# A change to a kernel

A Trainium2 kernel in Tile. Each change is traced through the code before it is run; then its result is given, and at the end why.

## The inputs

From the reference program:

~~~python
D_MODEL = 1024
BATCH = 1
SEQ = 1024
DEPTH = 1
GRID_W = 64
HEAD_DIM = 64
D_MIX = D_MODEL
A_HEADS = 8
A_KV_HEADS = 2
B_HEADS = 8
A_WIDTH = A_HEADS * HEAD_DIM
A_KV_WIDTH = A_KV_HEADS * HEAD_DIM
B_WIDTH = B_HEADS * HEAD_DIM
SPLITS = (A_WIDTH, A_KV_WIDTH, A_KV_WIDTH, A_WIDTH, B_WIDTH, B_WIDTH, B_WIDTH, B_WIDTH)
D_IN = sum(SPLITS)
Q_BLOCK = 128
AXIS_DIM = HEAD_DIM // 2
ROPE_PAIRS = AXIS_DIM // 2
ROPE_THETA = 10000.0
NA_KH = 8
NA_KW = 16
NA_COL_BLOCK = 16
NA_BAND = NA_COL_BLOCK + NA_KW
EPS = 1e-6
kernel_name = "hymba_gqa_axialrope_natten_encoder"
_drawn_inputs = setup_inputs
def setup_inputs(seed: int = 0) -> dict:
    key = jax.random.key(seed)
    ks = jax.random.split(key, 9)
    x = jax.random.normal(ks[0], (BATCH, SEQ, D_MODEL), jnp.float32)
    norm_gain = 1.0 + 0.02 * jax.random.normal(ks[1], (DEPTH, D_MODEL), jnp.float32)
    w_in = jax.random.normal(ks[2], (DEPTH, D_MODEL, D_IN), jnp.float32) * D_MODEL ** -0.5
    q_norm_a = 1.0 + 0.02 * jax.random.normal(ks[3], (DEPTH, HEAD_DIM), jnp.float32)
    k_norm_a = 1.0 + 0.02 * jax.random.normal(ks[4], (DEPTH, HEAD_DIM), jnp.float32)
    na_rpb = 0.02 * jax.random.normal(ks[5], (DEPTH, B_HEADS, 2 * NA_KH - 1, 2 * NA_KW - 1), jnp.float32)
    w_out = jax.random.normal(ks[6], (DEPTH, D_MIX, D_MODEL), jnp.float32) * D_MIX ** -0.5
    final_norm_gain = 1.0 + 0.02 * jax.random.normal(ks[7], (D_MODEL,), jnp.float32)
    return {"x": x, "norm_gain": norm_gain, "w_in": w_in, "q_norm_a": q_norm_a,
            "k_norm_a": k_norm_a, "na_rpb": na_rpb, "w_out": w_out,
            "final_norm_gain": final_norm_gain}
def setup_inputs(seed=0):
    import zlib
    import numpy as np
    out = dict(_drawn_inputs(seed))
    spreads = {}
    factors = {'norm_gain': 8.0,
     'q_norm_a': 8.0,
     'k_norm_a': 8.0,
     'na_rpb': 34.614,
     'final_norm_gain': 8.194}
    for name, (base, spread) in spreads.items():
        noise = np.random.default_rng([zlib.crc32(name.encode()), seed]).standard_normal(out[name].shape)
        drawn = base * np.exp(spread * noise) if base else spread * noise
        out[name] = __import__('jax').numpy.asarray(drawn.astype(out[name].dtype))
    for name, factor in factors.items():
        out[name] = (out[name] * factor).astype(out[name].dtype)
    return out
~~~

## The kernel

This version passes the check below. Parts that the changes do not touch are left out, as marked.

~~~python
from contextlib import ExitStack
import numpy as np
import concourse.bass as bass
import concourse.tile as tile
from concourse import mybir
from concourse._compat import with_exitstack
F32 = mybir.dt.float32
F16 = mybir.dt.float16
BF16 = mybir.dt.bfloat16
AF = mybir.ActivationFunctionType
OP = mybir.AluOpType
AX = mybir.AxisListType
PSUM = bass.MemoryType.PSUM
DRAM = bass.MemoryType.DRAM
P = 128
KC = 8
NU = 8
GC = 256
NH = 8
D = 64
NEG = -1.0e38
EPS = 1e-6
LN_P = 14.0 * float(np.log(2.0))
KVA, QA, QB, KB, VB, GA, GB = 0, 1, 3, 5, 7, 11, 9
ROW0 = [min(max(r - 4, 0), 8) for r in range(16)]
@with_exitstack
def kernel_body(ctx: ExitStack, tc: tile.TileContext, x: bass.AP, w: bass.AP, wo: bass.AP,
                              gain_in: bass.AP, gain_out: bass.AP, qk_gain: bass.AP, rpb: bass.AP,
                              rope: bass.AP, colmask: bass.AP, headmask: bass.AP, out: bass.AP):
    nc = tc.nc
    act, dve, pool, pe, sp = nc.scalar, nc.vector, nc.gpsimd, nc.tensor, nc.sync
    const = ctx.enter_context(tc.tile_pool(name="const", bufs=1))
    big = ctx.enter_context(tc.tile_pool(name="big", bufs=1))
# ... lines 34 to 45 stand in the diff
    ps_p = ctx.enter_context(tc.tile_pool(name="ps_p", bufs=2, space=PSUM))
    dram = ctx.enter_context(tc.tile_pool(name="dram", bufs=1, space=DRAM))
    def dap(t, off, ap):
        return bass.AP(tensor=t.tensor, offset=t.offset + off, ap=ap)
    def rows_of(t, u, width, off, n):
        R, j = divmod(u, 4)
        return dap(t, (R * 512 + j * 16) * width + off, [[64 * width, 8], [width, 16], [1, n]])
    ones = const.tile([P, P], F32, name="ones")
    pool.memset(ones, 1.0)
    expo = const.tile([P, 2 * NU], F32, name="expo")
    pool.memset(expo[:, :NU], -0.5)
    pool.memset(expo[:, NU:], 0.5)
    mh = expo[:, :NU]
    gain = const.tile([P, 1024], F32, tag="gain", name="gain_i")
    sp.dma_start(gain, dap(gain_in, 0, [[0, P], [1, 1024]]))
    qkg = const.tile([P, 4, D], F32, name="qkg")
    pool.dma_start(qkg, dap(qk_gain, 0, [[0, P], [D, 4], [1, D]]))
    hm = const.tile([P, 2], F32, name="hm")
    pool.dma_start(hm, headmask)
    raw = {}
    def load_w(g):
        t = wraw.tile([P, KC, GC], F32, tag="raw", name=f"raw{g}")
        src = w[g] if g < 13 else wo[g - 13]
        pool.dma_start(t, src)
        raw[g] = t
    load_w(0)
    load_w(1)
    sm = const.tile([P, 96], F32, name="sm")
    S_, RC, EC = 0, 17, 34
    GX, GXI, GQ, GK, SCA = 51, 52, 53, 54, 55
    SCB, NSB, FB, VF = 56, 58, 60, 62
    G2 = 70
    def col(i, n=1):
        return sm[:, i:i + n]
    dve.tensor_reduce(out=col(GXI), in_=gain, axis=AX.X, op=OP.max, apply_absolute_value=True)
    dve.tensor_scalar(col(GXI), col(GXI), 1e-30, 2.0 ** -10, op0=OP.max, op1=OP.mult)
    dve.reciprocal(col(GX), col(GXI))
    dve.tensor_scalar(gain, gain, col(GX), None, op0=OP.mult)
    for k, dst in ((0, GQ), (2, GK)):
        dve.tensor_reduce(out=col(dst), in_=qkg[:, k, :], axis=AX.X, op=OP.max, apply_absolute_value=True)
        dve.tensor_scalar(col(dst), col(dst), 1e-30, 2.0 ** -12, op0=OP.max, op1=OP.mult)
    dve.tensor_tensor(col(SCA), col(GQ), col(GK), op=OP.mult)
    dve.tensor_scalar(col(SCA), col(SCA), 0.125, None, op0=OP.mult)
    for dst in (GQ, GK):
        dve.reciprocal(col(dst), col(dst))
    for k in range(4):
        dve.tensor_scalar(qkg[:, k, :], qkg[:, k, :], col(GQ if k < 2 else GK), None, op0=OP.mult)
    tabs = stb.tile([P, 4, NU, D], F32, tag="klo", name="tabs")
    for k in range(4):
        pool.dma_start(tabs[:, k], rope[k % 2])
    for k in range(4):
# ... lines 97 to 105 stand in the diff
        pool.tensor_tensor(t1[:, 1:], t1[:, :1], mh[:, :1], op=OP.pow)
        dve.scalar_tensor_tensor(xt, xt, t1[:, 1:], gain, op0=OP.mult, op1=OP.mult)
        act.activation(hl[:, 0], xt, AF.Copy)
        dve.tensor_tensor(hl[:, 1], xt, hl[:, 0], op=OP.subtract)
        for i in range(2):
            sp.dma_start_transpose(hT[i][:, :, u * P:(u + 1) * P], hl[:, i])
# ... lines 112 to 123 stand in the diff
        pt = ps_p.tile([P, 512], F32, tag="pj", name=f"pss{g}")
        pe.matmul(pt[:, :1], ones, ss, start=True, stop=True)
        dve.tensor_scalar(ss, pt[:, :1], 2.0 ** -28, 1e-30, op0=OP.mult, op1=OP.add)
        pool.tensor_tensor(col(S_ + g), ss, mh[:, :1], op=OP.pow)
        act.activation(hi, rr, AF.Copy, scale=col(S_ + g))
        dve.scalar_tensor_tensor(lo, rr, col(S_ + g), hi, op0=OP.mult, op1=OP.subtract)
# ... lines 130 to 136 stand in the diff
            dve.tensor_tensor(t, col(RC + QB + hh), col(RC + KB + hh), op=OP.mult)
            dve.tensor_scalar(t, t, 2.0 ** 28 / 8, None, op0=OP.mult)
            dve.tensor_scalar(col(NSB + hh), t, -1.0, None, op0=OP.mult)
        dve.reciprocal(col(FB, 2), col(SCB, 2))
    def proj(g, u, dst):
        hi, lo = wp[g]
        n = 0
        for k in range(KC):
            for a, b in ((0, hi), (0, lo), (1, hi)):
                pe.matmul(dst, hT[a][:, k, u * P:(u + 1) * P], b[:, k], start=n == 0, stop=n == 23)
                n += 1
    def proj_pair(g, up):
        pt = ps_p.tile([P, 2, GC], F32, tag="pj", name=f"pj{g}_{up}")
        for i in range(2):
            proj(g, 2 * up + i, pt[:, i])
        return pt
    qTa = [st8.tile([P, 4, 1024], F16, tag="st8", name=f"qTa{i}") for i in range(2)]
    kTa = b6.tile([P, 3, 1024], F16, tag="b6", name="kTa")
    va = b6.tile([P, NU, 2, 2, D], F16, tag="b6", name="va")
    mixA = [mixp.tile([P, 512], F32, tag=f"mA{u}", name=f"mA{u}") for u in range(NU)]
    def split_q(stage, i, src_hi, q32, swap, nh):
        a, b = (D, 0) if swap else (0, D)
        return stage[:, i, :, a:a + D], stage[:, i, :, b:b + D]
    def norm_rope(g, up, src, nh, kq):
        n = 2 * nh
        s3 = src.rearrange("p a (h d) -> p a h d", d=D)
        sq = f2.tile([P, 2, nh, D], F32, tag="f2", name=f"sq{g}_{up}")
        act.activation(sq, s3, AF.Square)
        t = tiny.tile([P, 2, NU], F32, tag="t8", name=f"nt{g}_{up}")
        dve.tensor_reduce(out=t[:, 0, :n], in_=sq.rearrange("p a h d -> p (a h) d"), axis=AX.X, op=OP.add)
        dve.tensor_scalar(t[:, 0, :n], t[:, 0, :n], 1.0 / D, col(EC + g), op0=OP.mult, op1=OP.add)
        pool.tensor_tensor(t[:, 1, :n], t[:, 0, :n], mh[:, :n], op=OP.pow)
        qn = f2.tile([P, 2, nh, D], F32, tag="f2", name=f"qn{g}_{up}")
        rs = t[:, 1, :n].rearrange("p (a h) -> p a h", a=2)[:, :, :, None].to_broadcast([P, 2, nh, D])
        dve.tensor_tensor(qn, s3, rs, op=OP.mult)
        C = tabs[:, 2 * kq, 2 * up:2 * up + 2, None, :].to_broadcast([P, 2, nh, D])
        Sn = tabs[:, 2 * kq + 1, 2 * up:2 * up + 2, None, :].to_broadcast([P, 2, nh, D])
        t2 = f2.tile([P, 2, nh, D], F32, tag="f2", name=f"t2{g}_{up}")
        for a, b in ((0, 32), (32, 0)):
            pool.tensor_tensor(t2[:, :, :, a:a + 32], qn[:, :, :, b:b + 32], Sn[:, :, :, a:a + 32], op=OP.mult)
        pool.tensor_tensor(qn, qn, C, op=OP.mult)
        pool.tensor_tensor(qn, qn, t2, op=OP.add)
        return qn
    def eps_c2(g):
        t = col(EC + g)
        dve.reciprocal(t, col(RC + g))
        dve.tensor_tensor(t, t, t, op=OP.mult)
        dve.tensor_scalar(t, t, EPS, None, op0=OP.mult)
    def do_qa(hh, up):
        g = QA + hh
        pt = proj_pair(g, up)
        q = norm_rope(g, up, pt, 4, 0)
        stg = f2.tile([P, 2, 4, P], F16, tag="f2", name=f"qs{g}_{up}")
        a, b = (0, D) if hh == 0 else (D, 0)
        act.activation(stg[:, :, :, a:a + D], q, AF.Copy)
        dve.tensor_tensor(stg[:, :, :, b:b + D], q, stg[:, :, :, a:a + D], op=OP.subtract)
        for i in range(2):
            u = 2 * up + i
            sp.dma_start_transpose(qTa[hh][:, :, u * P:(u + 1) * P], stg[:, i].rearrange("p a b -> p (a b)"))
    def do_kva(up):
        pt = proj_pair(KVA, up)
        k = norm_rope(KVA, up, pt[:, :, :P], 2, 1)
        stg = f2.tile([P, 2, 3, P], F16, tag="f2", name=f"ks_{up}")
        act.activation(stg[:, :, :2, :D], k, AF.Copy)
        act.activation(stg[:, :, :2, D:], k, AF.Copy)
        dve.tensor_tensor(stg[:, :, 2, :].rearrange("p a (h d) -> p a h d", d=D), k, stg[:, :, :2, :D], op=OP.subtract)
        for i in range(2):
            u = 2 * up + i
            sp.dma_start_transpose(kTa[:, :, u * P:(u + 1) * P], stg[:, i].rearrange("p a b -> p (a b)"))
        vs = pt[:, :, P:].rearrange("p a (h d) -> p a h d", d=D)
        act.activation(va[:, 2 * up:2 * up + 2, :, 0, :], vs, AF.Copy, scale=2.0 ** -14)
        for i in range(2):
            dve.scalar_tensor_tensor(va[:, 2 * up + i, :, 1, :], vs[:, i], 2.0 ** -14, va[:, 2 * up + i, :, 0, :],
                                     op0=OP.mult, op1=OP.subtract)
    qTb = [stb.tile([P, 4, 1024], F16, tag=f"qTb{i}", name=f"qTb{i}") for i in range(2)]
    khh = stb.tile([P, NH, 1024], F16, tag="khh", name="khh")
    klo = None
    def do_qb(hh, up):
        pt = proj_pair(QB + hh, up)
        stg = f2.tile([P, 2, 2, 2, 2, D], F16, tag="f2", name=f"qbs{hh}_{up}")
        p4 = pt.rearrange("p a (h e d) -> p a h e d", e=2, d=D)
        for e in range(2):
            act.activation(stg[:, :, :, e, e, :], p4[:, :, :, e, :], AF.Copy, scale=2.0 ** -14)
            for i in range(2):
                dve.scalar_tensor_tensor(stg[:, i, :, e, 1 - e, :], p4[:, i, :, e, :], 2.0 ** -14,
                                         stg[:, i, :, e, e, :], op0=OP.mult, op1=OP.subtract)
# ... lines 223 to 228 stand in the diff
        n = 0
        for k in range(KC):
            for a, b in ((0, hi), (1, hi), (0, lo)):
# ... lines 232 to 245 stand in the diff
        stg = f2.tile([P, 2, 4, 2, D], F16, tag="f2", name=f"vs{hh}_{up}")
        p4 = pt.rearrange("p a (h d) -> p a h d", d=D)
        act.activation(stg[:, :, :, 0, :], p4, AF.Copy, scale=2.0 ** -14)
        for i in range(2):
            dve.scalar_tensor_tensor(stg[:, i, :, 1, :], p4[:, i], 2.0 ** -14, stg[:, i, :, 0, :],
                                     op0=OP.mult, op1=OP.subtract)
            pool.dma_start(rows_of(vscr, 2 * up + i, 1024, hh * 512, 512), stg[:, i].rearrange("p a b c -> p (a b c)"))
# ... lines 253 to 266 stand in the diff
            m = mixA[2 * up + i][:, hh * GC:(hh + 1) * GC]
            dve.scalar_tensor_tensor(m, th[:, i], col(G2 + hh), m, op0=OP.mult, op1=OP.mult)
    pv = {}
    sums = {}
    pts = {}
    def a_qk(hh, u, h):
        s = ps_s.tile([P, 1024], F32, tag="s", name=f"s{hh}_{u}_{h}")
        q = qTa[hh][:, h, u * P:(u + 1) * P]
        for c in range(2):
            cs = slice(c * 512, (c + 1) * 512)
            pe.matmul(s[:, cs], q, kTa[:, hh, cs], start=True, stop=False)
        r0 = hh * D
        for c in range(2):
            cs = slice(c * 512, (c + 1) * 512)
            pe.matmul(s[:, cs], q[r0:r0 + D], kTa[r0:r0 + D, 2, cs], start=False, stop=True)
        if h == 0:
            sums[hh, u] = tiny.tile([P, 4], F32, tag="sum", name=f"sum{hh}_{u}")
# ... lines 284 to 295 stand in the diff
        if h == 0:
            pv[hh, u] = ps_v.tile([P, NH, D], F32, tag="pv", name=f"pv{hh}_{u}")
        o = pv[hh, u][:, h]
        pt = pts.pop((hh, u, h))
        n = 0
        for kt in range(8):
            for a, b in ((0, 0), (0, 1), (8, 0)):
                pe.matmul(o, pt[:, a + kt], va[:, kt, hh, b, :], start=n == 0, stop=n == 23)
                n += 1
        if h == 3:
            sm4 = sums[hh, u]
            dve.reciprocal(sm4, sm4)
# ... lines 308 to 327 stand in the diff
            bias[R, i] = b6.tile([P, 4, 384], F32, tag="b6", name=f"bias{R}_{i}")
            pool.memset(bias[R, i], NEG)
    def load_bias(R, ty, hh):
        b = bias[R, hh]
        tt = {0: 2, 1: 1, 2: 0}[ty]
        for r in range(8):
            ra = 8 * R + r
            d0 = ROW0[ra] - ra + 7
            o0 = (ROW0[ra] - 4 * R) * 32
            pool.dma_start(b[r * 16:(r + 1) * 16, :, o0:o0 + 256],
                           dap(bscr, hh * 4 * 1440 + tt * 480 + d0 * 32, [[8 * 1440, 16], [1440, 4], [1, 256]]))
    vt = {}
    def load_v(R, j):
        t = st8.tile([P, 3, NH, 2, D], F16, tag="st8", name=f"v{R}_{j}")
        bs = min(max(16 * j - 8, 0), 32)
        for c in range(3):
            pool.dma_start(t[:, c].rearrange("p a b c -> p (a b c)"),
                           dap(vscr, ((4 * R + 4 * c) * 64 + bs) * 1024, [[64 * 1024, 4], [1024, 32], [1, 1024]]))
        vt[R, j] = t
    def b_qk(R, j, h):
        u = 4 * R + j
        hh, h4i = divmod(h, 4)
        bs = min(max(16 * j - 8, 0), 32)
        s = ps_s.tile([P, 384], F32, tag="s", name=f"sb{u}_{h}")
        q = qTb[hh][:, h4i, u * P:(u + 1) * P]
        r0 = (h % 2) * D
        def win(a):
            return a.rearrange("p (r c) -> p r c", c=64)[:, 4 * R:4 * R + 12, bs:bs + 32]
        pe.matmul(s, q, win(khh[:, h]), start=True, stop=False)
# ... lines 357 to 372 stand in the diff
        u = 4 * R + j
        if h == 0:
            pv["b", u] = ps_v.tile([P, NH, D], F32, tag="pv", name=f"pvb{u}")
        o = pv["b", u][:, h]
        pt = pts.pop(("b", u, h))
        n = 0
        for c in range(3):
            for a, b in ((0, 0), (0, 1), (3, 0)):
                pe.matmul(o, pt[:, a + c], vt[R, j][:, c, h, b, :], start=n == 0, stop=n == 8)
                n += 1
        if h == NH - 1:
# ... lines 384 to 494 stand in the diff
        for hh in range(2):
# ... lines 496 to 578 stand in the diff
    qa = np.concatenate([h * 64 + perm for h in range(8)])
    ka = 512 + np.concatenate([h * 64 + perm for h in range(2)])
    va = np.arange(640, 768)
    seg = lambda a: np.arange(a, a + 512)
    cols = np.concatenate([ka, va, qa, seg(1280), seg(1792), seg(2304), seg(2816), seg(768)])
    return cols, perm
def _shape_tables():
    t = np.arange(1024)
    inv = (10000.0 ** (-np.arange(16, dtype=np.float32) * np.float32(2.0 / 32))).astype(np.float32)
    ang = np.concatenate([(t // 64).astype(np.float32)[:, None] * inv, (t % 64).astype(np.float32)[:, None] * inv], 1)
    c, s = np.cos(ang).astype(np.float32), np.sin(ang).astype(np.float32)
    cos = np.concatenate([c, c], 1)
    sin = np.concatenate([-s, s], 1)
    order = t.reshape(2, 8, 4, 16).transpose(0, 2, 1, 3).reshape(8, 128)
    rope = np.stack([a[order].transpose(1, 0, 2) for a in (cos, sin)])
    cm = np.zeros((16, 8, 3, 15, 32), np.float32)
    for ty, j in ((0, 3), (1, 1), (2, 0)):
        bs = min(max(16 * j - 8, 0), 32)
        for c in range(16):
            cc = 16 * j + c
            st = min(max(cc - 8, 0), 48)
            kc = bs + np.arange(32)
            cm[c, :, ty] = np.where((kc >= st) & (kc < st + 16), 0.0, NEG)[None, None, :]
    hm = np.zeros((16, 8, 2), np.float32)
    hm[:, :4, 0] = 1.0
    hm[:, 4:, 1] = 1.0
    return np.ascontiguousarray(rope, dtype=np.float32), cm.reshape(128, 1440), hm.reshape(128, 2)
def _layout(x, norm_gain, w_in, q_norm_a, k_norm_a, na_rpb, w_out, final_norm_gain):
    cols, perm = _columns()
    rope, cm, hm = _shape_tables()
    swap = np.concatenate([perm[32:], perm[:32]])
    w = np.asarray(w_in)[0][:, cols].reshape(8, 128, 13, 256).transpose(2, 1, 0, 3)
    wo = np.asarray(w_out)[0].reshape(8, 128, 4, 256).transpose(2, 1, 0, 3)
    q, k = np.asarray(q_norm_a)[0], np.asarray(k_norm_a)[0]
    wide = np.pad(np.asarray(na_rpb)[0], ((0, 0), (0, 0), (16, 16)))
    rpb = np.stack([wide[:, :, o:o + 47] for o in (0, 8, 16)], axis=1)
    rpb = np.pad(rpb, ((0, 0), (0, 0), (0, 0), (0, 1)))
    return {
        "x": np.asarray(x)[0], "w": w, "wo": wo, "gain_in": np.asarray(norm_gain)[0],
        "gain_out": np.asarray(final_norm_gain), "qk_gain": np.stack([q[perm], q[swap], k[perm], k[swap]]),
        "rpb": rpb, "rope": rope, "colmask": cm, "headmask": hm,
    }
_INS = ["x", "w", "wo", "gain_in", "gain_out", "qk_gain", "rpb", "rope", "colmask", "headmask"]
_OUTS = [((1, 1024, 1024), "float32")]
def kernel(**inputs):
    import concourse.bacc as _bacc
    import concourse.tile as _tile
    from concourse import mybir as _mybir
    from concourse.bass_utils import run_bass_kernel_spmd as _run
    laid = _layout(**inputs)
    nc = _bacc.Bacc("TRN2", target_bir_lowering=False, num_devices=1)
    arrays, args = {}, []
    for name in _INS:
        a = np.ascontiguousarray(laid[name])
        arrays[f"in_{name}_dram"] = a
        args.append(nc.dram_tensor(f"in_{name}_dram", a.shape, _mybir.dt.from_np(a.dtype), kind="ExternalInput").ap())
    for i, (shape, dtype) in enumerate(_OUTS):
        dt = _mybir.dt.from_np(np.dtype(dtype))
        args.append(nc.dram_tensor(f"out_{i}_dram", shape, dt, kind="ExternalOutput").ap())
    args[-1] = args[-1][0]
    with _tile.TileContext(nc) as tc:
# ... lines 640 to 642 left out
~~~

## The check

Each version is built for the chip and then run in the instruction-level simulator with its race detector on. The run must end, and the outputs must be finite and agree with the reference within bounds. A version can fail by a data race, a semaphore race, a deadlock, NaN or inf, wrong values, a read of memory that it has not written, or a refusal by the build. The simulator fills memory that was never written with NaN and refuses most reads of bytes that still belong to an earlier tile. Tile gives a tile its slot at its first write; tiles of one tag take their slots in the order in which the code first writes them, while other ready work may be reordered; a deadlock over slots is found when the kernel is built.

## Change 1, to the kernel above

~~~diff
--- before.py
+++ after.py
@@ -34,12 +34,11 @@
     wraw = ctx.enter_context(tc.tile_pool(name="wraw", bufs=2))
     whl = ctx.enter_context(tc.tile_pool(name="whl", bufs=2))
     mixp = ctx.enter_context(tc.tile_pool(name="mixp", bufs=1))
-    f2 = ctx.enter_context(tc.tile_pool(name="f2", bufs=8))
+    f2 = ctx.enter_context(tc.tile_pool(name="f2", bufs=5))
+    w4 = ctx.enter_context(tc.tile_pool(name="w4", bufs=8))
     st8 = ctx.enter_context(tc.tile_pool(name="st8", bufs=3))
     b6 = ctx.enter_context(tc.tile_pool(name="b6", bufs=2))
     stb = ctx.enter_context(tc.tile_pool(name="stb", bufs=1))
-    f4 = ctx.enter_context(tc.tile_pool(name="f4", bufs=2))
-    h4 = ctx.enter_context(tc.tile_pool(name="h4", bufs=2))
     tiny = ctx.enter_context(tc.tile_pool(name="tiny", bufs=4))
     ps_s = ctx.enter_context(tc.tile_pool(name="ps_s", bufs=2, space=PSUM))
     ps_v = ctx.enter_context(tc.tile_pool(name="ps_v", bufs=2, space=PSUM))
@@ -97,9 +96,9 @@
         pool.tensor_tensor(tabs[:, k], tabs[:, k], qkg[:, k:k + 1, :].to_broadcast([P, NU, D]), op=OP.mult)
     hT = [big.tile([P, KC, 1024], F16, tag=f"hT{i}", name=f"hT{i}") for i in range(2)]
     def x_tile(u):
-        xt = f4.tile([P, 1024], F32, tag="x", name=f"x{u}", bufs=2)
+        xt = w4.tile([P, 1024], F32, tag="w", name=f"x{u}")
         sp.dma_start(xt, rows_of(x, u, 1024, 0, 1024))
-        hl = h4.tile([P, 2, 1024], F16, tag="hl", name=f"xhl{u}")
+        hl = w4.tile([P, 2, 1024], F16, tag="w", name=f"xhl{u}")
         t1 = tiny.tile([P, 2], F32, tag="t", name=f"xs{u}")
         act.activation(hl.rearrange("p a b -> p (a b)")[:, :1024].bitcast(BF16), xt, AF.Square, accum_out=t1[:, :1])
         dve.tensor_scalar(t1[:, :1], t1[:, :1], 1.0 / 1024, EPS, op0=OP.mult, op1=OP.add)
@@ -112,12 +111,8 @@
     wp = {}
     def prep_w(g):
         r = raw[g].rearrange("p a b -> p (a b)")
-        if g < 13:
-            t = whl.tile([P, 2, KC, GC], F16, tag="whl", name=f"whl{g}")
-            hi, lo = t[:, 0], t[:, 1]
-        else:
-            n0 = (g - 13) * GC
-            hi, lo = wout[0][:, :, n0:n0 + GC], wout[1][:, :, n0:n0 + GC]
+        t = whl.tile([P, 2, KC, GC], F16, tag="whl", name=f"whl{g}")
+        hi, lo = t[:, 0], t[:, 1]
         rr = raw[g]
         ss = tiny.tile([P, 1], F32, tag="t", name=f"wss{g}")
         act.activation(hi.bitcast(BF16), rr, AF.Square, accum_out=ss)
@@ -130,7 +125,7 @@
         dve.reciprocal(col(RC + g), col(S_ + g))
         if g < 13:
             dve.tensor_scalar(col(RC + g), col(RC + g), col(GXI), None, op0=OP.mult)
-            wp[g] = (hi, lo)
+        wp[g] = (hi, lo)
     def fin_scales():
         for hh in range(2):
             t = col(SCB + hh)
@@ -223,6 +218,7 @@
         for i in range(2):
             u = 2 * up + i
             sp.dma_start_transpose(qTb[hh][:, :, u * P:(u + 1) * P], stg[:, i].rearrange("p a b c d -> p (a b c d)"))
+    khs = {}
     def do_kb(hh, pr, R):
         hi, lo = wp[KB + hh]
         pt = ps_p.tile([P, 512], F32, tag="pj", name=f"kb{hh}_{pr}_{R}")
@@ -232,14 +228,17 @@
                 mv = hT[a][:, k, R * 512:(R + 1) * 512].rearrange("p (j r c) -> p r j c", j=4, r=8)
                 pe.matmul(pt, b[:, k, pr * P:(pr + 1) * P], mv, start=n == 0, stop=n == 23)
                 n += 1
-        kh = f2.tile([P, 512], F16, tag="f2", name=f"kh{hh}_{pr}_{R}")
+        if R == 0:
+            khs[0] = f2.tile([P, 1024], F16, tag="f2", name=f"kh{hh}_{pr}")
+        cs = slice(R * 512, (R + 1) * 512)
+        kh = khs[0][:, cs]
         act.activation(kh, pt, AF.Copy, scale=2.0 ** -14)
         pp = 2 * hh + pr
-        cs = slice(R * 512, (R + 1) * 512)
         dve.scalar_tensor_tensor(klo[:, pp, cs], pt, 2.0 ** -14, kh, op0=OP.mult, op1=OP.subtract)
-        for e in range(2):
-            for half in range(2):
-                pool.dma_start(khh[half * D:(half + 1) * D, 2 * pp + e, cs], kh[e * D:(e + 1) * D])
+        if R == 1:
+            for e in range(2):
+                for half in range(2):
+                    pool.dma_start(khh[half * D:(half + 1) * D, 2 * pp + e], khs[0][e * D:(e + 1) * D])
     vscr = dram.tile([1024, 2, 512], F16, name="vscr")
     def do_vb(hh, up):
         pt = proj_pair(VB + hh, up)
@@ -253,14 +252,14 @@
     mixB = None
     def do_gb(hh, up):
         pt = proj_pair(GB + hh, up)
-        th = f4.tile([P, 2, GC], F32, tag="sq", name=f"thb{hh}_{up}", bufs=1)
+        th = f2.tile([P, 2, GC], F32, tag="f2", name=f"thb{hh}_{up}")
         act.activation(th, pt, AF.Tanh, scale=col(G2 + 2 + hh))
         for i in range(2):
-            dve.scalar_tensor_tensor(mixB[2 * up + i][:, hh * GC:(hh + 1) * GC], th[:, i], 1.0, pt[:, i],
+            dve.scalar_tensor_tensor(mixB[up][:, i, hh * GC:(hh + 1) * GC], th[:, i], 1.0, pt[:, i],
                                      op0=OP.add, op1=OP.mult)
     def do_ga(hh, up):
         pt = proj_pair(GA + hh, up)
-        th = f4.tile([P, 2, GC], F32, tag="sq", name=f"tha{hh}_{up}", bufs=1)
+        th = f2.tile([P, 2, GC], F32, tag="f2", name=f"tha{hh}_{up}")
         act.activation(th, pt, AF.Tanh, scale=col(G2 + hh))
         dve.scalar_tensor_tensor(th, th, 1.0, pt, op0=OP.add, op1=OP.mult)
         for i in range(2):
@@ -284,12 +283,12 @@
         nm = tiny.tile([P, 1], F32, tag="t", name=f"nm{hh}_{u}_{h}")
         dve.tensor_reduce(out=nm, in_=s, axis=AX.X, op=OP.max, negate=True)
         dve.tensor_scalar(nm, nm, col(SCA), LN_P, op0=OP.mult, op1=OP.add)
-        hl = h4.tile([P, 2, 1024], F16, tag="hl", name=f"p{hh}_{u}_{h}")
-        p32 = f4.tile([P, 1024], F32, tag="x", name=f"p32{hh}_{u}_{h}")
+        hl = w4.tile([P, 2, 1024], F16, tag="w", name=f"p{hh}_{u}_{h}")
+        p32 = w4.tile([P, 1024], F32, tag="w", name=f"p32{hh}_{u}_{h}")
         act.activation(hl[:, 0], s, AF.Exp, bias=nm, scale=col(SCA))
         act.activation(p32, s, AF.Exp, bias=nm, scale=col(SCA), accum_out=sums[hh, u][:, h:h + 1])
         dve.tensor_tensor(hl[:, 1], p32, hl[:, 0], op=OP.subtract)
-        pt = h4.tile([P, 16, P], F16, tag="pt", name=f"pt{hh}_{u}_{h}")
+        pt = w4.tile([P, 16, P], F16, tag="w", name=f"pt{hh}_{u}_{h}")
         sp.dma_start_transpose(pt, hl.rearrange("p a b -> p (a b)"))
         pts[hh, u, h] = pt
     def a_pv(hh, u, h):
@@ -308,20 +307,24 @@
             dve.tensor_scalar(sm4, sm4, col(RC + KVA), 2.0 ** 14, op0=OP.mult, op1=OP.mult)
             dve.tensor_tensor(mixA[u][:, hh * GC:(hh + 1) * GC].rearrange("p (h d) -> p h d", d=D), pv[hh, u][:, :4],
                               sm4[:, :, None].to_broadcast([P, 4, D]), op=OP.mult)
-    bscr = dram.tile([P, 3, 15, 32], F32, name="bscr")
+    braw = dram.tile([P, 1440], F32, name="braw")
+    bscr = dram.tile([P, 1440], F32, name="bscr")
+    def gather_bias():
+        for c in range(16):
+            sp.dma_start(dap(braw, c * 8 * 1440, [[1440, 8], [32, 45], [1, 32]]),
+                         dap(rpb, 15 - c, [[45 * 48, 8], [48, 45], [1, 32]]))
     def build_bias():
-        bt = [b6.tile([P, 1440], F32, tag="b6", name=f"bt{i}") for i in range(2)]
-        U = bt[0].rearrange("p (t c) -> p t c", c=32)
-        for c in range(16):
-            pool.dma_start(U[c * 8:(c + 1) * 8], dap(rpb, 15 - c, [[45 * 48, 8], [48, 45], [1, 32]]))
-        pool.dma_start(bt[1], colmask)
-        return bt
-    def finish_bias(bt):
         t = tiny.tile([P, 1], F32, tag="t", name="fb")
         dve.tensor_scalar(t, hm[:, :1], col(FB), None, op0=OP.mult)
         dve.scalar_tensor_tensor(t, hm[:, 1:], col(FB + 1), t, op0=OP.mult, op1=OP.add)
-        dve.scalar_tensor_tensor(bt[0], bt[0], t, bt[1], op0=OP.mult, op1=OP.add)
-        pool.dma_start(bscr.rearrange("p t d c -> p (t d c)"), bt[0])
+        for i in range(2):
+            cs = slice(i * 720, (i + 1) * 720)
+            b = w4.tile([P, 720], F32, tag="w", name=f"bu{i}")
+            m = w4.tile([P, 720], F32, tag="w", name=f"bm{i}")
+            pool.dma_start(b, braw[:, cs])
+            pool.dma_start(m, colmask[:, cs])
+            dve.scalar_tensor_tensor(b, b, t, m, op0=OP.mult, op1=OP.add)
+            pool.dma_start(bscr[:, cs], b)
     bias = {}
     def new_bias(R):
         for i in range(2):
@@ -357,16 +360,17 @@
         pe.matmul(s, q[r0:r0 + D], win(klo[r0:r0 + D, h // 2]), start=False, stop=True)
         if h == 0:
             sums["b", u] = tiny.tile([P, NH], F32, tag="sumb", name=f"sumb{u}")
-        t = f4.tile([P, 2, 384], F32, tag="x", name=f"t{u}_{h}")
+        th = w4.tile([P, 2, 384], F32, tag="w", name=f"t{u}_{h}")
+        t = th[:, 0]
+        hl = th[:, 1].bitcast(F16).rearrange("p (a b) -> p a b", a=2)
         mx = tiny.tile([P, 1], F32, tag="t", name=f"mx{u}_{h}")
-        dve.tensor_tensor_reduce(out=t[:, 0], in0=s, in1=bias[R, hh][:, h4i], scale=1.0, scalar=-3e38,
+        dve.tensor_tensor_reduce(out=t, in0=s, in1=bias[R, hh][:, h4i], scale=1.0, scalar=-3e38,
                                  op0=OP.add, op1=OP.max, accum_out=mx)
         dve.tensor_scalar(mx, mx, col(NSB + hh), LN_P, op0=OP.mult, op1=OP.add)
-        hl = h4.tile([P, 2, 384], F16, tag="hl", name=f"pb{u}_{h}")
-        act.activation(hl[:, 0], t[:, 0], AF.Exp, bias=mx, scale=col(SCB + hh))
-        act.activation(t[:, 1], t[:, 0], AF.Exp, bias=mx, scale=col(SCB + hh), accum_out=sums["b", u][:, h:h + 1])
-        dve.tensor_tensor(hl[:, 1], t[:, 1], hl[:, 0], op=OP.subtract)
-        pt = h4.tile([P, 6, P], F16, tag="pt", name=f"ptb{u}_{h}")
+        act.activation(hl[:, 0], t, AF.Exp, bias=mx, scale=col(SCB + hh))
+        act.activation(t, t, AF.Exp, bias=mx, scale=col(SCB + hh), accum_out=sums["b", u][:, h:h + 1])
+        dve.tensor_tensor(hl[:, 1], t, hl[:, 0], op=OP.subtract)
+        pt = f2.tile([P, 6, P], F16, tag="f2", name=f"ptb{u}_{h}")
         sp.dma_start_transpose(pt, hl.rearrange("p a b -> p (a b)"))
         pts["b", u, h] = pt
     def b_pv(R, j, h):
@@ -384,111 +388,62 @@
             s8 = sums["b", u]
             dve.reciprocal(s8, s8)
             dve.tensor_tensor(s8, s8, col(VF, NH), op=OP.mult)
-            ot = f4.tile([P, NH, D], F32, tag="sq", name=f"ob{u}", bufs=1)
+            ot = f2.tile([P, NH, D], F32, tag="f2", name=f"ob{u}")
             dve.tensor_tensor(ot, pv["b", u], s8[:, :, None].to_broadcast([P, NH, D]), op=OP.mult)
-            m = mixB[u].rearrange("p (h d) -> p h d", d=D)
+            m = mixB[u // 2][:, u % 2].rearrange("p (h d) -> p h d", d=D)
             dve.tensor_tensor(m, m, ot, op=OP.mult)
+    mT, x2, rws = {}, {}, {}
     def out_split(u):
-        t = tiny.tile([P, 4], F32, tag="t4", name=f"os{u}")
-        hl = h4.tile([P, 2, 1024], F16, tag="hl", name=f"mhl{u}")
-        for i, m in enumerate((mixA[u], mixB[u])):
+        t = tiny.tile([P, 4], F32, tag="t4", name=f"os{u}", bufs=8)
+        hl = w4.tile([P, 2, 1024], F16, tag="w", name=f"mhl{u}")
+        src = (mixA[u], mixB[u // 2][:, u % 2])
+        for i, m in enumerate(src):
             act.activation(hl[:, 0, i * 512:(i + 1) * 512].bitcast(BF16), m, AF.Square, accum_out=t[:, i:i + 1])
         dve.tensor_tensor(t[:, 0:1], t[:, 0:1], t[:, 1:2], op=OP.add)
         dve.tensor_scalar(t[:, 0:1], t[:, 0:1], 2.0 ** -30, 1e-36, op0=OP.mult, op1=OP.add)
         pool.tensor_tensor(t[:, 2:3], t[:, 0:1], mh[:, :1], op=OP.pow)
         dve.reciprocal(t[:, 3:4], t[:, 2:3])
-        for i, m in enumerate((mixA[u], mixB[u])):
+        for i, m in enumerate(src):
             c = slice(i * 512, (i + 1) * 512)
             act.activation(hl[:, 0, c], m, AF.Copy, scale=t[:, 2:3])
             dve.scalar_tensor_tensor(hl[:, 1, c], m, t[:, 2:3], hl[:, 0, c], op0=OP.mult, op1=OP.subtract)
-        mT = h4.tile([P, 16, P], F16, tag="pt", name=f"mT{u}")
-        sp.dma_start_transpose(mT, hl.rearrange("p a b -> p (a b)"))
-        rw = tiny.tile([P, 4], F32, tag="rw", name=f"rw{u}")
-        dve.tensor_scalar(rw, col(RC + 13, 4), t[:, 3:4], None, op0=OP.mult)
-        return mT, rw
-    def out_proj(u, mT, rw):
-        xt = f4.tile([P, 1024], F32, tag="x", name=f"xr{u}")
-        sp.dma_start(xt, rows_of(x, u, 1024, 0, 1024))
-        for c in range(2):
-            pt = ps_p.tile([P, 512], F32, tag="pj", name=f"po{u}_{c}")
+        sp.dma_start_transpose(mT[u], hl.rearrange("p a b -> p (a b)"))
+        rws[u] = t[:, 3:4]
+    def out_alloc():
+        a = stb.tile([P, 4, 16, P], F16, tag="khh", name="mT0")
+        b = big.tile([P, 4, 16, P], F16, tag="hT0", name="mT1")
+        c = big.tile([P, 4, 1024], F32, tag="hT1", name="x20")
+        d = [stb.tile([P, 2, 1024], F32, tag=f"qTb{i}", name=f"x2{i + 1}") for i in range(2)]
+        for u in range(NU):
+            mT[u] = (a, b)[u // 4][:, u % 4]
+            x2[u] = c[:, u] if u < 4 else d[(u - 4) // 2][:, u % 2]
+    def load_x2(u):
+        sp.dma_start(x2[u], rows_of(x, u, 1024, 0, 1024))
+    def out_proj(g, up):
+        pt = ps_p.tile([P, 2, GC], F32, tag="pj", name=f"po{g}_{up}")
+        hi, lo = wp[g]
+        for i in range(2):
             n = 0
             for k in range(KC):
-                for a, b in ((0, 0), (0, 1), (8, 0)):
-                    pe.matmul(pt, mT[:, a + k], wout[b][:, k, c * 512:(c + 1) * 512], start=n == 0, stop=n == 23)
+                for a, b in ((0, hi), (0, lo), (8, hi)):
+                    pe.matmul(pt[:, i], mT[2 * up + i][:, a + k], b[:, k], start=n == 0, stop=n == 23)
                     n += 1
-            for i in range(2):
-                g = 2 * c + i
-                cs = slice(g * GC, (g + 1) * GC)
-                dve.scalar_tensor_tensor(xt[:, cs], pt[:, i * GC:(i + 1) * GC], rw[:, g:g + 1], xt[:, cs],
-                                         op0=OP.mult, op1=OP.add)
+        cs = slice((g - 13) * GC, (g - 12) * GC)
+        for i in range(2):
+            u = 2 * up + i
+            rw = tiny.tile([P, 1], F32, tag="t", name=f"rw{g}_{u}")
+            dve.tensor_tensor(rw, rws[u], col(RC + g), op=OP.mult)
+            dve.scalar_tensor_tensor(x2[u][:, cs], pt[:, i], rw, x2[u][:, cs], op0=OP.mult, op1=OP.add)
+    def final(u):
         t = tiny.tile([P, 2], F32, tag="t", name=f"of{u}")
-        y = h4.tile([P, 1024], F32, tag="hl", name=f"y{u}")
-        act.activation(y, xt, AF.Square, accum_out=t[:, :1])
+        y = w4.tile([P, 1024], F32, tag="w", name=f"y{u}")
+        act.activation(y, x2[u], AF.Square, accum_out=t[:, :1])
         dve.tensor_scalar(t[:, :1], t[:, :1], 1.0 / 1024, EPS, op0=OP.mult, op1=OP.add)
         pool.tensor_tensor(t[:, 1:], t[:, :1], mh[:, :1], op=OP.pow)
-        dve.scalar_tensor_tensor(y, xt, t[:, 1:], gout, op0=OP.mult, op1=OP.mult)
+        dve.scalar_tensor_tensor(y, x2[u], t[:, 1:], gout, op0=OP.mult, op1=OP.mult)
         sp.dma_start(rows_of(out, u, 1024, 0, 1024), y)
-    for u in range(NU):
-        x_tile(u)
-        if u == 0:
-            prep_w(0)
-        if u == 2:
-            prep_w(1)
-    eps_c2(KVA)
-    for up in range(4):
-        do_kva(up)
-    load_w(2)
-    eps_c2(QA)
-    for up in range(4):
-        do_qa(0, up)
-        if up == 0:
-            prep_w(2)
-            eps_c2(QA + 1)
-            load_w(3)
-    work = []
-    def grp(g, steps, extra=None):
-        for i, f in enumerate(steps):
-            work.append(f)
-            if i == 0:
-                def nxt(g=g):
-                    prep_w(g + 1)
-                    if g + 2 < 17:
-                        load_w(g + 2)
-                work.append(nxt)
-        if extra:
-            work.append(extra)
     def L(f, *a):
         return lambda: f(*a)
-    def start_klo():
-        nonlocal klo
-        klo = stb.tile([P, 4, 1024], F16, tag="klo", name="klo_t")
-    grp(2, [L(do_qa, 1, up) for up in range(4)], start_klo)
-    grp(3, [L(do_qb, 0, up) for up in range(4)])
-    grp(4, [L(do_qb, 1, up) for up in range(4)])
-    grp(5, [L(do_kb, 0, pr, R) for pr in range(2) for R in range(2)])
-    grp(6, [L(do_kb, 1, pr, R) for pr in range(2) for R in range(2)], fin_scales)
-    grp(7, [L(do_vb, 0, up) for up in range(4)])
-    grp(8, [L(do_vb, 1, up) for up in range(4)])
-    def interleave(units, work, skew, qk, pvf):
-        n = len(units)
-        w = 0
-        for i in range(n + skew):
-            if i < n:
-                qk(*units[i])
-            if i >= skew:
-                pvf(*units[i - skew])
-            while w < len(work) * (i + 1) // (n + skew):
-                work[w]()
-                w += 1
-    unitsA = [(hh, u, h) for hh in range(2) for u in range(NU) for h in range(4)]
-    bt = []
-    interleave(unitsA, work, 2, a_qk, a_pv)
-    btile = build_bias()
-    finish_bias(btile)
-    for hh in range(2):
-        dve.tensor_scalar(col(G2 + 2 + hh), col(RC + GB + hh), 0.5, None, op0=OP.mult) if False else None
-    work = []
-    mixB = [f2.tile([P, 512], F32, tag="f2", name=f"mB{u}") for u in range(NU)]
     def half(dst, g):
         dve.tensor_scalar(col(dst), col(RC + g), 0.5, None, op0=OP.mult)
     def vfac():
@@ -496,83 +451,98 @@
             t = tiny.tile([P, 1], F32, tag="t", name=f"vf{hh}")
             dve.tensor_tensor(t, col(RC + VB + hh), col(G2 + 2 + hh), op=OP.mult)
             dve.tensor_scalar(col(VF + 4 * hh, 4), t.to_broadcast([P, 4]), 2.0 ** 14, None, op0=OP.mult)
-    def grp2(g, dst, steps):
-        work.append(L(half, dst, g))
-        for i, f in enumerate(steps):
-            work.append(f)
-            if i == 0:
-                work.append(L(prep_w, g + 1))
-                work.append(L(load_w, g + 2))
-    half(G2 + 2, GB)
-    for up in range(4):
-        do_gb(0, up)
-        if up == 0:
-            prep_w(GB + 1)
-            load_w(GB + 2)
-    half(G2 + 3, GB + 1)
-    vfac()
-    for hh in range(1):
-        pass
-    work = []
-    work += [L(do_gb, 1, 0), L(prep_w, GA), L(load_w, GA + 1)] + [L(do_gb, 1, up) for up in range(1, 4)]
-    work += [L(half, G2, GA), L(do_ga, 0, 0), L(prep_w, GA + 1), L(load_w, 13)] + [L(do_ga, 0, up) for up in range(1, 4)]
-    work += [L(half, G2 + 1, GA + 1), L(do_ga, 1, 0), L(load_w, 14)] + [L(do_ga, 1, up) for up in range(1, 4)]
-    def b_units(R):
-        return [("L", R, 0, 0)] + [(R, 0, h) for h in range(NH)]
-    def b_list(R):
-        ev = []
-        for ty, js in ((0, (0,)), (1, (1, 2)), (2, (3,))):
-            for hh in range(2):
-                ev.append(("bias", R, ty, hh))
-                for h in range(4 * hh, 4 * hh + 4):
-                    for j in js:
-                        ev.append(("u", R, j, h))
-        return ev
-    def run_b(R, work, skew):
-        new_bias(R)
-        for j in range(3):
-            load_v(R, j)
-        ev = b_list(R)
-        pend = []
-        units = [e for e in ev if e[0] == "u"]
-        total = len(units) + skew
-        done = 0
+    def grp(g, steps, pre=(), post=()):
+        w = list(pre) + [steps[0], L(prep_w, g + 1)] if g < 16 else list(pre) + [steps[0]]
+        if g + 2 < 17:
+            w.append(L(load_w, g + 2))
+        return w + list(steps[1:]) + list(post)
+    def interleave(units, work, skew, qk, pvf, head=0):
+        n = len(units)
         w = 0
-        def fill():
-            nonlocal w
-            while w < len(work) * done // total:
+        while w < head:
+            work[w]()
+            w += 1
+        left = len(work) - w
+        for i in range(n + skew):
+            if i < n:
+                qk(*units[i])
+            if i >= skew:
+                pvf(*units[i - skew])
+            while w - head < left * (i + 1) // (n + skew):
                 work[w]()
                 w += 1
-        for e in ev:
-            if e[0] == "bias":
-                load_bias(*e[1:])
-                continue
-            b_qk(*e[1:])
-            pend.append(e)
-            if len(pend) > skew:
-                z = pend.pop(0)
-                b_pv(*z[1:])
-                if z[2] == 0 and z[3] == NH - 1:
-                    load_v(R, 3)
-            done += 1
-            fill()
-        for z in pend:
-            b_pv(*z[1:])
-            done += 1
-            fill()
-    run_b(0, work, 2)
-    wout = [big.tile([P, KC, 1024], F16, tag=f"hT{i}", name=f"wout{i}") for i in range(2)]
+    def start_klo():
+        nonlocal klo
+        klo = stb.tile([P, 4, 1024], F16, tag="klo", name="klo_t")
+    UP = range(4)
+    for u in range(NU):
+        x_tile(u)
+        if u == 0:
+            prep_w(0)
+        if u == 2:
+            prep_w(1)
+    load_w(2)
+    eps_c2(KVA)
+    for up in UP:
+        do_kva(up)
+    gather_bias()
+    eps_c2(QA)
+    for f in grp(1, [L(do_qa, 0, up) for up in UP]):
+        f()
+    work = grp(2, [L(do_qa, 1, up) for up in UP], [L(eps_c2, QA + 1)], [start_klo])
+    work += grp(3, [L(do_qb, 0, up) for up in UP])
+    work += grp(4, [L(do_qb, 1, up) for up in UP])
+    kbs = [(pr, R) for pr in range(2) for R in range(2)]
+    work += grp(5, [L(do_kb, 0, pr, R) for pr, R in kbs])
+    work += grp(6, [L(do_kb, 1, pr, R) for pr, R in kbs], (), [fin_scales, build_bias])
+    work += grp(7, [L(do_vb, 0, up) for up in UP])
+    work += grp(8, [L(do_vb, 1, up) for up in UP], (), [L(load_v, 0, 0)])
+    interleave([(hh, u, h) for hh in range(2) for u in range(NU) for h in range(4)], work, 2, a_qk, a_pv)
+    mixB = [w4.tile([P, 2, 512], F32, tag="w", name=f"mB{u}") for u in range(4)]
     gout = const.tile([P, 1024], F32, tag="gain", name="gain_o")
     sp.dma_start(gout, dap(gain_out, 0, [[0, P], [1, 1024]]))
+    work = grp(9, [L(do_gb, 0, up) for up in UP], [L(half, G2 + 2, 9)])
+    head = len(work) - 2
+    work += grp(10, [L(do_gb, 1, up) for up in UP], [L(half, G2 + 3, 10), vfac])
+    work += grp(11, [L(do_ga, 0, up) for up in UP], [L(half, G2, 11)])
+    work += grp(12, [L(do_ga, 1, up) for up in UP], [L(half, G2 + 1, 12)])
+    tail = 4
+    late = work[-tail:]
+    work = work[:-tail]
+    units = []
+    for R in range(2):
+        for ty, js in ((0, (0,)), (1, (1, 2)), (2, (3,))):
+            for h in range(NH):
+                for j in js:
+                    units.append((R, j, h))
+    def b_unit(R, j, h):
+        if j in (0, 1, 3) and h % 4 == 0:
+            if j == 0 and h == 0:
+                new_bias(R)
+                for i in range(R == 0, 3):
+                    load_v(R, i)
+            load_bias(R, {0: 0, 1: 1, 3: 2}[j], h // 4)
+        b_qk(R, j, h)
+    def b_done(R, j, h):
+        b_pv(R, j, h)
+        if (j, h) == (0, NH - 1):
+            load_v(R, 3)
+    interleave(units, work, 3, b_unit, b_done, head)
+    out_alloc()
+    for u in range(NU):
+        load_x2(u)
+    for i, f in enumerate(late):
+        f()
+        if i:
+            out_split(2 * i - 2)
+            out_split(2 * i - 1)
+    out_split(6)
+    out_split(7)
     for g in range(13, 17):
-        if g >= 15:
-            load_w(g)
-        prep_w(g)
-    def out_tile(u):
-        out_proj(u, *out_split(u))
-    run_b(1, [L(out_tile, u) for u in range(4)], 2)
-    for u in range(4, 8):
-        out_tile(u)
+        for f in grp(g, [L(out_proj, g, up) for up in UP]):
+            f()
+    for u in range(NU):
+        final(u)
 def _columns():
     half = np.arange(32)
     perm = np.array([a * 32 + h * 16 + i for h in range(2) for a in range(2) for i in range(16)])
~~~

### Trace

1. Hunks in order.
 - Pools: `f2` goes from 8 to 5 buffers, new `w4` has 8, and `f4`/`h4` are gone.
 - `x_tile`: `xt` and `hl` move to `w4` tag "w".
 - `prep_w`: always a `whl` tile, and `wp[g]` is set for every g.
 - `do_kb`: one `[P, 1024]` `khs[0]` per pr, with its DMAs at R == 1.
 - `do_gb`/`do_ga`: `th` in `f2`; `mixB[up][:, i, ...]`.
 - `a_qk`: `hl`, `p32`, `pt` in "w".
 - Bias: DRAM `braw`, `gather_bias` on sp, `build_bias` in two halves of 720.
 - `b_qk`: one `th` holds `t` and `hl`; `pt` moves to `f2`.
 - `b_pv`: `ob` in `f2`; `m` indexes `mixB[u // 2][:, u % 2]`.
 - Output: `out_alloc` reuses tags khh, hT0, hT1, qTb0/1; `out_proj` runs per g; `final` is added.
 - Driver: `grp`, `interleave` with `head`, `b_unit`, `b_done`, `late`.

2. Space. The old pools took 8×2 KiB (f2), 2×4+2 KiB (f4) and 16 KiB (h4), which is 42 KiB. The new ones take 5×2 and 8×4 KiB, also 42 KiB. `mT0` is 4·16·128·2 = 16 KiB in khh (16 KiB), `mT1` and `x20` are 16 KiB each in the hT tags, and `x21`/`x22` are 8 KiB in 8 KiB tags. In tiny, t4 gains four buffers and the rw tag's four go. There is no growth.

3. Could `khs[0]` be read half written? R runs 0 then 1 within each pr in `kbs`. Columns 0–511 are written at R == 0 and 512–1023 at R == 1, and the DMAs `khs[0][e * D:(e + 1) * D]` follow both in code order. The tile's accesses are tracked, so this closes.

4. `braw`: 16 DMAs write partitions c·8..c·8+7, 45·32 = 1440 elements each, which is all 128 rows. `build_bias` reads `braw[:, cs]` later, and the 1440 stride agrees with the offsets in `load_bias`. `FB` is set by `fin_scales`, placed directly before `build_bias` in the same `post` list. All names have writers.

5. Slots of "w" in phase A: at unit i the live tiles are `pt` of i−2 and i−1 plus `hl`, `p32`, `pt` of i, which is 5 of 8. `build_bias` adds four more in two pairs, `b` and `m` together, each pair released without needing a later one. No cycle appears.

6. Slots of `f2` in phase B: when `pt` of unit i is first written, the `pt` tiles of i−3..i−1 are live, so 4 of 5. `th` or `ob` then takes the fifth, or the one freed by `b_pv`. This fits.

7. st8: `load_v(1, 0..2)` runs at i = 32, while the pv of units 29–31 (j = 3) is still to be issued. v1_0 and v1_1 take the slots of v0_1 and v0_2. v1_2 needs v0_3, whose last reader is `b_pv(0, 3, 7)` at i = 34. That reader needs neither v1_2 nor the bias of R = 1, so v1_2 only waits.

8. `b_qk`: `t` is the first 384 floats of `th` and `hl` covers the other 1536 bytes. `act.activation(t, t, AF.Exp, ...)` overwrites `t` after `hl[:, 0]` was computed from it, in code order on the same tile, so the tracked dependency keeps that order.

9. Now the order of gates against `b_pv`. Question: when `b_pv` first reaches `h == NH - 1`, have `vfac` and `do_gb(1, 0)` been traced? The list from `grp(9, ...)` is: 0 half, 1 gb(0,0), 2 prep_w(10), 3 load_w(11), 4 gb(0,1), 5 gb(0,2), 6 gb(0,3). Its length is 7, so `head = len(work) - 2` = 5. `grp(10, ...)` adds 7 half, 8 `vfac`, 9 gb(1,0), 10 prep_w(11), 11 load_w(12), 12–14 gb(1,1..3). Groups 11 and 12 add 7 each: 29 in all. `tail = 4` leaves 25.

10. In `interleave`, the head runs indices 0–4 and `left` = 20. n = 64 and skew = 3, so the divisor is 67. Units start with R = 0, `js = (0,)`, h 0..7, so unit 7 is (0, 0, 7). `pvf(*units[i - skew])` reaches it at i = 10, before that trip's `while`. After trip i = 9 the bound is 20·10//67 = 200//67 = 2, so only indices 5 and 6 (gb(0,2), gb(0,3)) have run. Index 7 comes at the end of trip 10 (220//67 = 3), index 8 at i = 13 (280//67 = 4), and index 9 at i = 16 (340//67 = 5).

11. What does `b_done(0, 0, 7)` then read? First `dve.tensor_tensor(s8, s8, col(VF, NH), op=OP.mult)`. Columns 62–69 of `sm` are written only by `dve.tensor_scalar(col(VF + 4 * hh, 4), ...)` in `vfac`, which is traced later, so these bytes have had no write. Then `dve.tensor_tensor(m, m, ot, ...)` reads all 512 columns of `mixB[0][:, 0]`. Only columns 0–255 exist, from `do_gb(0, 0)`; columns 256–511 come from `do_gb(1, 0)` at i = 16.

12. Could the scheduler repair this by moving `vfac` earlier? Dependencies follow traced accesses. A write traced after a read is ordered behind it, so the read stays first on every schedule. In the old driver `do_gb(0, ·)`, `half(G2 + 3, ...)` and `vfac()` stood before `run_b(0, ...)`; that guarantee is gone. By the same count, index 9's `do_gb(1, 0)` would afterwards overwrite the product for u = 0 in columns 256–511.

13. How would it show? The `VF` bytes hold the never-written filling. The unwritten half of `mixB[0]` sits in a "w" slot that phase A filled earlier, so its bytes belong to an earlier tile and their read is refused. Both are reads of unwritten data. NaN would also flow through `s8` and `ot`, so a report as NaN is the near alternative.

14. Remaining places: in `late`, out_split(0) and (1) follow ga(1,0) from index 23, and each later pair follows its ga. `x2` is loaded before `out_proj` adds to it. `wp[13..16]` come from `grp`. These are sound.

15. Weighing: the premature read of `col(VF, NH)` and of half of `mixB[0]` is certain on every schedule and comes at the eleventh trip of phase B. The forecast is failure by a read of memory not written, with NaN as the second label.

Verdict before the run: it reads memory that it has not written, or goes out of bounds (chance of passing: 4 in 100).

### Result

The version read memory that it had not written, or went out of bounds.

~~~text
RuntimeError: Attempt to read data for sbuf tensor sm_114 (id: 13) accessed memory that's uninitialized
~~~

## Trying a fix

Steps 9 to 11 found this fault. The message's `sm_114` is `sm`, of which `b_pv` reads `col(VF, NH)`, columns 62 to 69, at i = 10. `vfac`, index 8, and `do_gb(1, 0)`, index 9, lie beyond `head` = 5. `do_gb(1, 1)`, index 12, is also late: `b_pv(0, 2, 7)` precedes it at i = 26.

~~~diff
--- before.py
+++ after.py
@@ -503,6 +503,6 @@
     sp.dma_start(gout, dap(gain_out, 0, [[0, P], [1, 1024]]))
     work = grp(9, [L(do_gb, 0, up) for up in UP], [L(half, G2 + 2, 9)])
+    work += grp(10, [L(do_gb, 1, up) for up in UP], [L(half, G2 + 3, 10), vfac])
     head = len(work) - 2
-    work += grp(10, [L(do_gb, 1, up) for up in UP], [L(half, G2 + 3, 10), vfac])
     work += grp(11, [L(do_ga, 0, up) for up in UP], [L(half, G2, 11)])
     work += grp(12, [L(do_ga, 1, up) for up in UP], [L(half, G2 + 1, 12)])
~~~

Groups 9 and 10 hold 15 items, so `head` becomes 13: `vfac`, all `do_gb(0, up)` and `do_gb(1, 0)` and `(1, 1)` precede the first unit. The other 12 put `do_gb(1, 2)` at i = 5 and `do_gb(1, 3)` at i = 11, before their readers. Space is unchanged, and `late` keeps its items. Weight slots rotate in the same order. The main risk is a fault in the output stage, which the first run may never have reached. Chance of passing: 85 in 100.

The patched version passed the check.

The run confirms that no unwritten read remains and that the outputs agree; the patched version was not run on a chip. The patch cures the fault. It gives up part of the spreading: eight more items of `work` are traced before the first unit, though `do_gb(1, 1)` is needed only at i = 26. One moved line was the whole patch, and no other printed place needs mending.

## Why change 1 failed

Tile takes its dependencies from the traced accesses, so a write traced after a read of the same bytes cannot come before it. That the read is traced first comes from the code, and that it fails from the checker's refusal of unwritten bytes. Before the change, `do_gb(0, up)`, `half(G2 + 3, GB + 1)` and `vfac()` stood ahead of `run_b(0, work, 2)`.

The second fault follows the same rule: `b_pv` reads the gate in `mixB` and writes the product over it, so a gate written after that also overwrites the product. A chip would be harmed (not run): the code multiplies by stale bytes, and `do_gb(1, 0)` then overwrites a finished product.

The trace in hindsight. The forecast was right. Steps 9 to 11 decided it, and their counts hold. The message settles step 13's alternative: the refusal of `sm` came before any NaN report and before the `mixB[0]` read, which follows it in `b_pv`. The second fault, the unwritten half of `mixB[0]` and its later overwrite, is absent from the patched version, where `do_gb(1, 0)` is traced before the first unit. The trace did not carry the same count on to `mixB[1]`, which was also late for u = 2.

To carry over. When a driver is rewritten so that filler work is spread over the trips of a software pipeline, compute for each value that the pipeline's consumer reads the trip in which its producer is traced and the trip of its first read, including whether filler comes before or after the consumer within a trip.
